# A change to a kernel

A Trainium2 kernel in raw Bass. Each change is traced through the code before it is run; then its result is given, and at the end why.

## The inputs

From the reference program:

~~~python
D_MODEL = 1024
BATCH = 1
SEQ = 1024
DEPTH = 1
ATTN_HEADS = 8
KV_HEADS = 2
Q_PER_KV = ATTN_HEADS // KV_HEADS
HEAD_DIM = 64
D_ATTN = ATTN_HEADS * HEAD_DIM
D_KV = KV_HEADS * HEAD_DIM
WINDOW = 128
BLOCK = 128
NUM_BUCKETS = 32
MAX_DISTANCE = 128
D_SSM = 512
SSM_GROUP = 16
N_SSM_GROUPS = D_SSM // SSM_GROUP
SSM_STATE = 64
N_DIRS = 2
N_BRANCHES = 2
EPS = 1e-6
NEG_INF = -1e30
D_IN = D_ATTN + 2 * D_KV + D_ATTN + 2 * D_SSM + N_BRANCHES * D_MODEL
SPLITS = (D_ATTN,
          D_ATTN + D_KV,
          D_ATTN + 2 * D_KV,
          2 * D_ATTN + 2 * D_KV,
          2 * D_ATTN + 2 * D_KV + D_SSM,
          2 * D_ATTN + 2 * D_KV + 2 * D_SSM)
GRID_W = 64
CTX_LEN = 256
D_RWKV = 512
D_CONV = 512
RWKV_HEAD = 64
RWKV_HEADS = D_RWKV // RWKV_HEAD
CONV_WIDTH = 3
LORA_W = 64
LORA_A = 64
LORA_G = 128
N_EXPERTS = 16
EC_CAPACITY = 2
D_EXPERT = 1024
NORM_EPS = 1e-6
GN_EPS = 64e-5
RWKV_COLS = 3 * D_RWKV + LORA_W + LORA_A + LORA_G
CONV_COLS = 3 * D_CONV
def setup_inputs(seed=0):
    out = dict(first_inputs(seed))
    for name, value in second_inputs(seed + 1).items():
        if name != "x":
            out[name + "_2"] = value
    return out
def setup_inputs(seed=0):
    import zlib
    import numpy as np
    out = dict(_drawn_inputs(seed))
    spreads = {}
    factors = {'norm_gain': 8.0,
     'b_gate': 8.0,
     'attn_sink': 8.0,
     'rel_bias_table': 2.845,
     'ssm_a_re': 64.0,
     'ssm_a_im': 40.56,
     'ssm_log_dt': 40.432,
     'ssm_b_re': 54.728,
     'ssm_b_im': 53.576,
     'ssm_c_re': 53.4,
     'ssm_c_im': 53.264,
     'b_glu': 8.0,
     'ctx_2': 16.882,
     'c_ctx_2': 23.427,
     'norm1_g_2': 5.202,
     'norm2_g_2': 35.408,
     'w_lora_up_2': 64.0,
     'a0_2': 2.703,
     'k_k_2': 43.808,
     'k_a_2': 4.899,
     'gn_g_2': 180.909,
     'gn_b_2': 200.0,
     'final_g_2': 7.427,
     'w0_2': 3.311}
    for name, (base, spread) in spreads.items():
        noise = np.random.default_rng([zlib.crc32(name.encode()), seed]).standard_normal(out[name].shape)
        drawn = base * np.exp(spread * noise) if base else spread * noise
        out[name] = __import__('jax').numpy.asarray(drawn.astype(out[name].dtype))
    for name, factor in factors.items():
        out[name] = (out[name] * factor).astype(out[name].dtype)
    return out
~~~

## The kernel

This version passes the check below. Parts that the changes do not touch are left out, as marked.

~~~python
import concourse.bass as bass
from concourse import mybir
from concourse.alu_op_type import AluOpType as ALU
from contextlib import ExitStack
f32 = mybir.dt.float32
u32 = mybir.dt.uint32
ACT = mybir.ActivationFunctionType
AX = mybir.AxisListType
ds = bass.ds
P = 128
S = 1024
D = 1024
# ... lines 13 to 15 left out
HD, PAIRS = 64, 4
NEG = -1e30
PJ_Q, PJ_K, PJ_V, PJ_ZA, PJ_ZS, PJ_N = 0, 4, 5, 6, 10, 14
GC, GN, ST = 16, 32, 64
CT = 8
# ... lines 21 to 39 left out
def spread(ap, axis, n):
    ap = ap.unsqueeze(axis)
    shape = list(ap.shape)
    shape[axis] = n
    return ap.to_broadcast(shape)
# ... lines 45 to 54 left out
    def sb(self, name, shape, dt=f32):
        return self.ctx.enter_context(self.nc.sbuf_tensor(f"{self.name}_{name}", shape, dt))
# ... lines 57 to 70 left out
def norm_transpose(nc, name, T, src, blocks, hT, col0, gain, shift):
    with Phase(nc, name) as ph:
        xt = ph.sb("xt", [P, 2, D])
# ... lines 74 to 76 left out
        tmp = ph.sb("tmp", [P, KD, P])
# ... lines 78 to 82 left out
        with nc.Block() as block:
# ... lines 84 to 93 left out
            def _(act):
                with act.Fori(0, blocks // 2) as j:
                    for s in range(2):
                        act.wait_ge(x_loaded[s], 16 * j + 16)
                        nc.scalar.activation(sq[:], xt[:, s, :], ACT.Square, accum_out=ss[:, 0:1]).then_inc(summed, 1)
# ... lines 99 to 101 left out
            def _(dve):
                with dve.Fori(0, blocks // 2) as j:
                    for s in range(2):
# ... lines 105 to 110 left out
                        nc.vector.tensor_scalar(xn[:], xt[:, s, :], ss[:, 3:4], None, ALU.mult).then_inc(normed, 1)
                        dve.wait_ge(transposed, b + 1)
                        g = spread(gain, 2, P)
                        dst = hT[:, :, ds(b * P + col0, P)]
# ... lines 115 to 118 left out
                        if shift is not None:
                            dve.wait_ge(scaled, 2 * b + 2)
                            nc.vector.tensor_tensor(dst, tmp[:], spread(shift, 2, P), ALU.add).then_inc(evacuated, 1)
# ... lines 122 to 128 left out
def project(nc, name, T, w_dram, blocks, hT, halves, evacuate):
    with Phase(nc, name) as ph:
# ... lines 131 to 136 left out
        with nc.Block() as block:
# ... lines 138 to 158 left out
            def _(act):
                act.sem_inc(evacuated[0], 2)
                with act.Fori(0, blocks // 2) as j:
                    for s in range(2):
                        act.wait_ge(summed[0], 2 * j + s + 1)
                        nc.scalar.activation(evacuate[:, ds(2 * j + s, 1), halves[0][0]:halves[0][1]],
                                             acc[:, 2 * s:2 * s + 1, :], ACT.Copy).then_inc(evacuated[0], 1)
# ... lines 166 to 173 left out
def project_u(nc, T, w_dram, hT, uc):
    with Phase(nc, "pu") as ph:
# ... lines 176 to 179 left out
        with nc.Block() as block:
# ... lines 181 to 194 left out
            def _(act):
                for t in range(CT):
                    act.wait_ge(summed, t + 1)
                    nc.scalar.activation(uc[:, :, :, t, :].rearrange("p a g c -> p (a g) c"),
                                         acc[:, t % 4, :].rearrange("p (g c) -> p g c", c=GC), ACT.Copy).then_inc(evacuated, 1)
def silu_in_place(nc, pj, first, count):
    with Phase(nc, "silu") as ph:
        done = ph.sem("done")
        with nc.Block() as block:
            @block.scalar
            def _(act):
                for b in range(first, first + count):
                    nc.scalar.activation(pj[:, b, :], pj[:, b, :], ACT.Silu).then_inc(done, 1)
# ... lines 208 to 243 left out
def attention(nc, T, pj, bias, sinks):
    with Phase(nc, "attn") as ph:
        kv = ph.sb("kv", [P, 2, (NB + 2) * P])
        qst = ph.sb("qst", [P, PAIRS, P])
        kst = ph.sb("kst", [P, 3 * P])
# ... lines 249 to 260 left out
        turned, pT_act, pT_dve, summed, gated, own = (
            ph.sem(n) for n in ("turned", "pT_act", "pT_dve", "summed", "gated", "own"))
# ... lines 263 to 268 left out
        with nc.Block() as block:
# ... lines 270 to 275 left out
            def _(act):
                act.wait_ge(padded, 3)
                def body(n):
# ... lines 279 to 282 left out
                    nc.scalar.activation(kst[:].unsqueeze(1), kv[:, 0:1, ds(n * P, 3 * P)], ACT.Copy).then_inc(staged, 1)
                    nc.scalar.activation(vst[:].unsqueeze(1), kv[:, 1:2, ds(n * P, 3 * P)], ACT.Copy).then_inc(staged, 1)
                    act.wait_ge(v_turned, n + 1)
                    nc.scalar.activation(vrow[:], pV[:, 0:3 * P].rearrange("p (j c) -> p j c", c=P), ACT.Copy).then_inc(v_ready, 1)
                    for g in range(2):
# ... lines 288 to 294 left out
                        act.wait_ge(turned, it + 1)
                        nc.scalar.activation(pT[:, 0:2, :], pP[:, 0:2, :], ACT.Copy).then_inc(pT_act, 1)
                blocks(act, body)
            @block.tensor
            def _(pe):
                def body(n):
# ... lines 301 to 306 left out
                    for g in range(2):
                        it = 2 * n + g
                        half = slice(g * HD, g * HD + HD)
# ... lines 310 to 316 left out
                        last.then_inc(turned, 1)
# ... lines 318 to 325 left out
            def _(dve):
                def body(n):
                    edge = n if isinstance(n, int) else None
                    for g in range(2):
# ... lines 330 to 349 left out
                        nc.vector.tensor_tensor(sc[:], sc[:], spread(rec, 2, 3 * P), ALU.mult).then_inc(probs, 1)
                        me.end()
                        dve.wait_ge(turned, it + 1)
                        nc.vector.tensor_copy(pT[:, 2, :], pP[:, 2, :]).then_inc(pT_dve, 1)
                        dve.wait_ge(summed, it + 1)
                        half = slice(g * HD, g * HD + HD)
                        z = pj[half, PJ_ZA:PJ_ZA + PAIRS, ds(n * P, P)]
                        nc.vector.tensor_tensor(z, pV[half, :].rearrange("p (h q) -> p h q", q=P), z, ALU.mult).then_inc(gated, 1)
                blocks(dve, body)
def s5(nc, T, uc, I, yT):
    DG = 2 * GP
    with Phase(nc, "s5") as ph:
# ... lines 362 to 394 left out
        with nc.Block() as block:
# ... lines 396 to 431 left out
            def _(act):
                with act.Fori(0, PASSES) as a:
# ... lines 434 to 440 left out
                    nc.scalar.activation(um[:].rearrange("p g n -> p (g n)").rearrange("p (b x) -> p b x", b=2), pB[:], ACT.Copy).then_inc(q["u_ready"], 1)
                    act.wait_ge(q["v_turned"], a + 1)
                    nc.scalar.activation(v[:].rearrange("p r d n -> p (r d n)").rearrange("p (b x) -> p b x", b=4), pA[:], ACT.Copy).then_inc(q["v_ready"], 1)
# ... lines 444 to 500 left out
            def _(dve):
# ... lines 502 to 506 left out
                with dve.Fori(0, PASSES) as a:
# ... lines 508 to 580 left out
                    for r in range(2):
                        p0, p1 = spread(vw[:, 0], 3, GC), spread(vw[:, 1], 3, GC)
                        b0, b1 = spread(bb[:, r], 2, CT), spread(bb[:, 1 - r], 2, CT)
                        tmp = st1[:, 0].rearrange("p (d t c) -> p d t c", t=CT, c=GC)
                        me.step(V.tensor_tensor(bv[:, r], b0, p0, ALU.mult))
                        me.step(V.tensor_tensor(tmp, b1, p1, ALU.mult))
                        V.tensor_tensor(bv[:, r], bv[:, r], tmp, ALU.add if r else ALU.subtract).then_inc(q["bv_ready"], 1)
# ... lines 588 to 637 left out
def glu(nc, wglu, bglu, yT, pj):
    with Phase(nc, "glu") as ph:
# ... lines 640 to 642 left out
        w_loaded, summed, sig, gated, done = (ph.sem(n) for n in ("w_loaded", "summed", "sig", "gated", "done"))
        todo = [(e, h) for e in range(4) for h in range(2)]
        with nc.Block() as block:
# ... lines 646 to 666 left out
            def _(dve):
                for n, (e, h) in enumerate(todo):
                    hs = slice(h * 512, (h + 1) * 512)
                    dve.wait_ge(sig, n + 1)
                    nc.vector.tensor_tensor(sg[:, n % 2, :], sg[:, n % 2, :], yT[:, e, hs], ALU.mult).then_inc(done, 1)
                    dve.wait_ge(done, n + 1)
                    z = pj[:, PJ_ZS + e, hs]
                    nc.vector.tensor_tensor(z, sg[:, n % 2, :], z, ALU.mult).then_inc(gated, 1)
def merge(nc, w_dram, bg, hT, pj, merged):
    KW = 2 * KD + 8
    with Phase(nc, "merge") as ph:
# ... lines 678 to 681 left out
        w_free, summed, sig, weighed, done = (ph.sem(n) for n in ("w_free", "summed", "sig", "weighed", "done"))
        passed = ph.sem("passed")
        with nc.Block() as block:
# ... lines 685 to 691 left out
            def _(pe):
                pe.sem_inc(w_free, 2)
                with pe.Fori(0, KD // 2) as j:
                    for s in range(2):
                        pe.wait_ge(w_loaded[s], 16 * j + 16)
                        for h in range(2):
                            hs = slice(h * 512, (h + 1) * 512)
                            pe.wait_ge(done, 2 * (2 * j + s) + h + 1)
# ... lines 700 to 719 left out
            def _(dve):
                dve.sem_inc(done, 2)
                with dve.Fori(0, KD) as b:
                    for h in range(2):
# ... lines 724 to 728 left out
                        nc.vector.tensor_tensor(merged[:, ds(b, 1), h * 512:(h + 1) * 512], sg[:, h, 0:1, :], sg[:, h, 1:2, :], ALU.add).then_inc(done, 1)
def out_norm(nc, name, parts, w_dram, x_dram, gate, gain, y_dram):
    with Phase(nc, name) as ph:
# ... lines 732 to 734 left out
        xt = ph.sb("xt", [P, D])
# ... lines 736 to 742 left out
        with nc.Block() as block:
            @block.sync
            def _(sp):
                sp.dma_start(w[:], w_dram).then_inc(q["w_loaded"], 16)
                sp.dma_start(row[:], (gate if gate is not None else gain).to_broadcast([P, D])).then_inc(q["w_loaded"], 16)
                with sp.Fori(0, NB) as b:
                    sp.wait_ge(q["added"], b + 1)
                    sp.dma_start(xt[:], x_dram[ds(b * P, P), :]).then_inc(q["x_loaded"], 16)
# ... lines 751 to 764 left out
            def _(act):
                act.sem_inc(q["stored"], 16)
                act.sem_inc(q["summed"], 1)
                with act.Fori(0, NB) as b:
                    act.wait_ge(q["summed"], b + 1)
                    k = 0
                    for t, n in parts:
                        nc.scalar.activation(stage[:, k:k + n, :], t[:, :, ds(b * P, P)], ACT.Copy).then_inc(q["staged"], 1)
# ... lines 773 to 779 left out
            def _(dve):
                dve.sem_inc(q["added"], 1)
                with dve.Fori(0, NB) as b:
# ... lines 783 to 786 left out
                    if gate is not None:
                        nc.vector.tensor_tensor(y[:], a, row[:], ALU.mult).then_inc(q["gated"], 1)
                        dve.wait_ge(q["gated"], b + 1)
                        nc.vector.tensor_tensor(y[:], y[:], xt[:], ALU.add).then_inc(q["added"], 1)
                        dve.wait_ge(q["added"], b + 2)
                        dve.sem_inc(q["ready"], 1)
                    else:
                        nc.vector.tensor_tensor(y[:], a, xt[:], ALU.add).then_inc(q["added"], 1)
# ... lines 795 to 831 left out
CTX = 256
# ... lines 833 to 836 left out
HP = 4
CK = 64
NCK = TOK // CK
CTX_CK = CTX // CK
GN_EPS = 64e-5
def modulation(nc, T, I, mod_dram, modc):
    N = 6 * D // 512
    with Phase(nc, "ada") as ph:
# ... lines 845 to 851 left out
        c_loaded, c_ready, w_free, summed, added, turned, stored, done = (
            ph.sem(n) for n in ("c_loaded", "c_ready", "w_free", "summed", "added", "turned", "stored", "done"))
        with nc.Block() as block:
# ... lines 855 to 870 left out
            def _(pe):
# ... lines 872 to 883 left out
                last.then_inc(turned, 1)
            @block.vector
            def _(dve):
# ... lines 887 to 892 left out
                dve.wait_ge(turned, 1)
                nc.vector.tensor_copy(modc[:], pc[:]).then_inc(done, 1)
# ... lines 895 to 905 left out
def shifted_projection(nc, w_dram, hT, mu, cls, pT):
    with Phase(nc, "sp") as ph:
# ... lines 908 to 915 left out
        with nc.Block() as block:
# ... lines 917 to 936 left out
            def _(act):
                act.sem_inc(copied, 2)
                with act.Fori(0, RW_N // 2) as j:
                    for s in range(2):
                        act.wait_ge(summed, 2 * j + s + 1)
                        act.wait_ge(mixed, 2 * j + s + 1)
                        nc.scalar.activation(raw[:, s, 0:CTX], acc[:, 3 * s, 0:CTX], ACT.Copy).then_inc(own, 1)
                        nc.scalar.activation(raw[:, s, CTX:TOK], acc[:, 3 * s + 1:3 * s + 3, :].rearrange("p c n -> p (c n)"), ACT.Copy).then_inc(own, 1)
# ... lines 945 to 980 left out
def short_convolution(nc, w_dram, hT, taps, bx_dram):
    with Phase(nc, "cv") as ph:
# ... lines 983 to 992 left out
        with nc.Block() as block:
# ... lines 994 to 1022 left out
            def _(act):
                with act.Fori(0, 4) as b:
                    act.wait_ge(summed, b + 1)
                    act.wait_ge(ready, b + 1)
                    nc.scalar.activation(bc[:], acc[:, 0:4, :].rearrange("p (a c) n -> p a (c n)", a=2), ACT.Copy).then_inc(copied, 1)
# ... lines 1028 to 1051 left out
def rwkv_prepare(nc, T, I, pT, nkk, asum, ac_dram, bonus_dram):
    cuts = [(0, 512), (512, 1024), (1024, TOK)]
    with Phase(nc, "rp") as ph:
# ... lines 1055 to 1067 left out
        with nc.Block() as block:
            @block.sync
            def _(sp):
                for dst, src in ((lora[:], I["lora"]), (wa0[:], I["wa0"]), (kcols[:], I["kcols"]), (restart[:], I["restart"].to_broadcast([P, TOK]))):
                    sp.dma_start(dst, src).then_inc(q["loaded"], 16)
# ... lines 1073 to 1104 left out
            def _(pe):
# ... lines 1106 to 1116 left out
                for i in range(2 * HP):
# ... lines 1118 to 1121 left out
                    for half, first in ((slice(0, 64), 0), (slice(64, P), 3)):
                        for c, (a, e) in enumerate(cuts):
                            last = nc.tensor.matmul(acc[:, first + c, 0:e - a], lora[half, d, b * P:(b + 1) * P], pT[half, LB, a:e], start=True, stop=True)
# ... lines 1125 to 1134 left out
            def _(dve):
# ... lines 1136 to 1155 left out
                for d in range(2):
# ... lines 1157 to 1176 left out
                    for b in range(HP):
                        av = ac[:, CTX_CK:, 0, b, :]
# ... lines 1179 to 1185 left out
                for n in range(2 * HP):
                    b, h = n // 2, n % 2
                    x = slice(CTX + h * 512, CTX + (h + 1) * 512)
# ... lines 1189 to 1196 left out
def rwkv_chunks(nc, T, I, pT, nkk, ac_dram, y):
    LEVELS = 5
    with Phase(nc, "rc") as ph:
        q, t = [], []
        ka = ph.sb("ka", [P, HP])
        names = ("loaded", "decays", "stk", "bd", "v_staged", "m_done", "v_done", "rows_done", "rows_act", "lt_ready", "lab_done",
                 "x_ready", "t1_done", "t1_ready", "xp_done", "x_next", "v_stk", "v_bd", "g_done", "g_stk", "u_done", "u_stk", "u_bd",
                 "y_done", "y_added", "s_done", "s_bd", "state", "own", "lr_ready")
        ka_loaded, cleared = ph.sem("ka_loaded"), ph.sem("cleared")
# ... lines 1206 to 1224 stand in the diff
            with eng.Fori(CTX_CK, NCK) as i:
                body(i, lambda d: (i * CK) if d == 0 else (TOK - CK + CTX - i * CK),
                     lambda d: (i * CK - CTX) if d == 0 else (TOK - CK - i * CK))
        def chunk_of(d, i, ctx):
            if d == 0:
                return i
            return (CTX_CK - 1 - i) if ctx else (NCK - 1 + CTX_CK - i)
        passed = ph.sem("passed")
        with nc.Block() as block:
            @block.sync
            def _(sp):
                sp.dma_start(ka[:], I["kcols"][:, 1, :]).then_inc(ka_loaded, 16)
                def body(i, at, out):
                    for d in range(2):
                        sp.wait_ge(q[d]["state"], i + 1)
                        hold(sp, passed)
                        sp.dma_start(t[d]["ac"][:], ac_dram[d, ds(chunk_of(d, i, out is None), 1)].rearrange("o p a h t -> (o p) a h t")).then_inc(q[d]["loaded"], 16)
                run(sp, body)
            @block.scalar
            def _(act):
                A = nc.scalar
                def body(i, at, out):
                    for d in range(2):
                        b, s = t[d], q[d]
                        act.wait_ge(s["loaded"], 16 * i + 16)
                        A.activation(b["e_out"][:], b["ac"][:, 2], ACT.Exp).then_inc(s["decays"], 1)
                        A.activation(b["e_neg"][:], b["ac"][:, 1], ACT.Exp, scale=-1.0).then_inc(s["decays"], 1)
# ... lines 1252 to 1264 stand in the diff
                        A.activation(b["gs"][:], b["ps"][3][:, 2:4, :].rearrange("p a (h t) -> p (a h) t", t=CK), ACT.Copy).then_inc(s["g_stk"], 1)
# ... lines 1266 to 1280 stand in the diff
                    for d in range(2):
                        b, s = t[d], q[d]
                        pool.wait_ge(s["state"], i + 1)
                        hold(pool, passed)
# ... lines 1285 to 1307 stand in the diff
                        b, s = t[d], q[d]
                        me = Own(dve, s["own"], i, OWN)
                        own.append(me)
                        tk = ds(at(d), CK)
                        kb, rb, nk = pT[:, KB:KB + HP, tk], pT[:, RB:RB + HP, tk], nkk[:, :, tk]
                        a = b["ac"][:, 0]
                        dve.wait_ge(s["state"], i + 1)
                        dve.wait_ge(s["loaded"], 16 * i + 16)
                        hold(dve, passed)
                        me.mark(V.tensor_tensor(b["bst"][:], nk, a, ALU.mult))
                        me.mark(V.scalar_tensor_tensor(b["tmp"][:], a, -1.0, spread(ka[:], 2, CK), ALU.add, ALU.mult))
                        dve.wait_ge(s["decays"], 3 * i + 3)
                        me.mark(V.tensor_tensor(b["ar"][:, :, 0:CK], nk, b["e_out"][:], ALU.mult))
                        me.step(V.tensor_tensor(b["ar"][:, :, CK:], rb, b["e_in"][:], ALU.mult))
                        me.mark(V.scalar_tensor_tensor(b["bst"][:], b["bst"][:], -1.0, b["e_neg"][:], ALU.mult, ALU.mult))
                        me.step(V.scalar_tensor_tensor(b["kst"][:], b["tmp"][:], 1.0, kb, ALU.add, ALU.mult))
                        V.tensor_tensor(b["kst"][:], b["kst"][:], b["e_neg"][:], ALU.mult).then_inc(s["stk"], 1)
                        me.end()
                    for d in range(2):
# ... lines 1327 to 1330 left out
                        V.tensor_tensor(bd(b["ltbd"][:]), spread(pm[:, :, 0:CK], 2, 2), mask4(strict[:]), ALU.mult).then_inc(s["lt_ready"], 1)
                        V.tensor_tensor(bd(b["lakbd"][:]), spread(pk[:, :, 0:CK], 2, 2), mask4(strict[:]), ALU.mult).then_inc(s["lr_ready"], 1)
                        V.tensor_tensor(b["lrb"][:], pm[:, :, CK:], spread(incl[:], 1, HP), ALU.mult).then_inc(s["lr_ready"], 1)
                        V.tensor_tensor(b["lrk"][:], pk[:, :, CK:], spread(incl[:], 1, HP), ALU.mult).then_inc(s["lr_ready"], 1)
                        dve.wait_ge(s["lt_ready"], i + 1)
                        V.tensor_tensor(b["xt"][:], b["ltbd"][:], spread(T.level[1 - d][0][:], 1, HP), ALU.mult).then_inc(s["x_ready"], 1)
                        dve.wait_ge(s["x_ready"], 4 * i + 1)
                        V.tensor_tensor(b["xt"][:], b["xt"][:], spread(ident[:], 1, HP), ALU.add).then_inc(s["x_ready"], 1)
                    for d in range(2):
                        b, s = t[d], q[d]
                        dve.wait_ge(s["lab_done"], i + 1)
                        V.tensor_tensor(b["x"][:], b["ps"][2][:], spread(T.level[d][0][:], 1, HP), ALU.mult).then_inc(s["x_ready"], 1)
                        dve.wait_ge(s["x_ready"], 4 * i + 3)
                        V.tensor_tensor(b["x"][:], b["x"][:], spread(ident[:], 1, HP), ALU.add).then_inc(s["x_ready"], 1)
                    for l in range(LEVELS):
# ... lines 1346 to 1358 stand in the diff
                            dve.wait_ge(s["y_done"], i - CTX_CK + 1)
                            if d:
                                dve.wait_ge(q[0]["y_added"], i - CTX_CK + 1)
                            hold(dve, passed)
                            yv = y[:, :, ds(out(d), CK)]
                            V.tensor_tensor(yv, b["ps"][0][:, 0:2, :].rearrange("p a (h t) -> p (a h) t", t=CK), yv, ALU.add).then_inc(s["y_added"], 1)
                            if d:
                                dve.wait_ge(s["y_added"], i - CTX_CK + 1)
                        dve.wait_ge(s["s_done"], i + 1)
                        V.tensor_tensor(b["tmp"][:], b["ps"][1][:, 0:2, :].rearrange("p a (h t) -> p (a h) t", t=CK), b["s"][:], ALU.add).then_inc(s["sum"], 1)
                        dve.wait_ge(s["sum"], i + 1)
                        end = b["e_in"][:, :, CK - 1:CK] if d == 0 else b["e_in"][:, :, 0:1]
                        V.tensor_tensor(b["s"][:], b["tmp"][:], end.to_broadcast([P, HP, CK]), ALU.mult).then_inc(s["state"], 1)
                for d in range(2):
                    q[d]["sum"] = ph.sem(f"sum{d}")
                run(dve, body)
            @block.tensor
            def _(pe):
                M, TR = nc.tensor.matmul, nc.tensor.transpose
                def small(ps, first):
                    return ps[:, first:first + 2, :].rearrange("p a (h t) -> p (a h) t", t=CK)
                def body(i, at, out):
                    for d in range(2):
# ... lines 1382 to 1388 stand in the diff
                            last = M(ps[1][:, h, :], b["kbd"][:, h, :], b["ar"][:, h, :], start=True, stop=True)
                        last.then_inc(s["m_done"], 1)
                        for h in range(HP):
                            TR(ps[2][:, h, :], b["bbd"][:, h, :], ident[:])
                        for h in range(HP):
                            last = TR(ps[3][:, h, :], b["kbd"][:, h, :], ident[:])
                        last.then_inc(s["rows_done"], 1)
                    for d in range(2):
                        b, s = t[d], q[d]
                        ps = b["ps"]
                        pe.wait_ge(s["v_staged"], i + 1)
# ... lines 1400 to 1408 stand in the diff
                            last = TR(ps[2][:, h, :], b["ltbd"][:, h, :], ident[:])
                        last.then_inc(s["lab_done"], 1)
                    for l in range(LEVELS):
                        for d in range(2):
                            b, s = t[d], q[d]
                            ps = b["ps"]
                            if l == 0:
                                pe.wait_ge(s["x_ready"], 4 * i + 4)
                                pe.wait_ge(s["lr_ready"], 3 * i + 3)
# ... lines 1418 to 1424 stand in the diff
                            ps = b["ps"]
# ... lines 1426 to 1434 stand in the diff
                        ps = b["ps"]
                        pe.wait_ge(s["v_stk"], i + 1)
                        for h in range(HP):
                            M(small(ps[3], 2)[:, h, :], b["lakbd"][:, h, :], b["vs"][:, h, :], start=True, stop=False)
                            last = M(small(ps[3], 2)[:, h, :], b["abd"][:, h, :], b["s"][:, h, :], start=False, stop=True)
                        last.then_inc(s["g_done"], 1)
                    for d in range(2):
                        b, s = t[d], q[d]
                        ps = b["ps"]
                        pe.wait_ge(s["g_stk"], i + 1)
                        pe.wait_ge(s["x_next"], (2 * LEVELS - 1) * (i + 1))
                        for h in range(HP):
                            last = M(small(ps[3], 0)[:, h, :], b["xt"][:, h, :], b["gs"][:, h, :], start=True, stop=True)
                        last.then_inc(s["u_done"], 1)
                    for d in range(2):
                        b, s = t[d], q[d]
                        ps = b["ps"]
                        pe.wait_ge(s["u_stk"], i + 1)
                        for h in range(HP):
# ... lines 1454 to 1461 stand in the diff
                                M(o, b["ubd"][:, h, :], b["lrb"][:, h, :], start=True, stop=False)
                                M(o, b["vbd"][:, h, :], b["lrk"][:, h, :], start=False, stop=False)
                                last2 = M(o, b["sbd"][:, h, :], b["ar"][:, h, CK:], start=False, stop=True)
                            last2.then_inc(s["y_done"], 1)
                            pe.wait_ge(s["y_done"], i - CTX_CK + 1)
                            pe.sem_inc(s["s_done"], 1)
                        else:
                            last.then_inc(s["s_done"], 1)
                run(pe, body)
def rwkv_output(nc, T, I, pT, y, bonus_dram, bx_dram, aT, bT):
    with Phase(nc, "ro") as ph:
# ... lines 1473 to 1476 left out
        names = ("loaded", "mean", "centred", "squares", "var", "varp", "root", "own", "gate", "done")
        q = {n: ph.sem(n) for n in names}
        todo = [(b, h) for b in range(HP) for h in range(2)]
        with nc.Block() as block:
            @block.sync
            def _(sp):
                for dst, src in ((gup[:], I["g_up"]), (cols[:], I["gn_cols"]), (bT[:], bx_dram), (aT[:], bonus_dram)):
                    sp.dma_start(dst, src).then_inc(q["loaded"], 16)
            @block.tensor
            def _(pe):
                pe.wait_ge(q["loaded"], 64)
                for n, (b, h) in enumerate(todo):
                    s, hs = n % 2, slice(h * 512, (h + 1) * 512)
                    if n >= 2:
                        pe.wait_ge(q["done"], n - 1)
# ... lines 1492 to 1501 left out
            def _(dve):
# ... lines 1503 to 1505 left out
                for n, (b, h) in enumerate(todo):
                    s, hs = n % 2, slice(h * 512, (h + 1) * 512)
# ... lines 1508 to 1518 left out
                    V.tensor_tensor(aT[:, b, hs], acc[:, s, 2, :], t[:, s, 0, :], ALU.mult).then_inc(q["done"], 1)
def second_mixer(nc, I, T, xmid, x2, mod_dram, ab):
# ... lines 1521 to 1523 left out
    with Phase(nc, "b2") as b2:
        names = ["ones_bd", "mean_bd", "blockmask"] + [f"{k}{d}" for d in range(2) for k in ("strict",)]
        sq = {n: b2.sb(n, [P, P]) for n in names}
        T.ones_bd, T.mean_bd, T.blockmask = sq["ones_bd"], sq["mean_bd"], sq["blockmask"]
        T.strict = [sq["strict0"], sq["strict1"]]
        T.incl = [b2.sb(f"incl{d}", [P, CK]) for d in range(2)]
        T.level = [[b2.sb(f"level{d}{l}", [P, P]) for l in range(6)] for d in range(2)]
        loads = [(sq[n][:], I["squares"][i]) for i, n in enumerate(names)]
        loads += [(T.level[d][l][:], I["levels"][d, l]) for d in range(2) for l in range(6)]
# ... lines 1533 to 1563 left out
def route(nc, T, I, x2, xn_dram, ab, chosen, weight):
    with Phase(nc, "rt") as ph:
        xt = ph.sb("xt", [P, 2, D])
        xn = ph.sb("xn", [P, 2, D])
        sq = ph.sb("sq", [P, D])
        tmp = ph.sb("tmp", [P, KD, P])
# ... lines 1570 to 1593 left out
        with nc.Block() as block:
            @block.sync
            def _(sp):
                for dst, src in ((rw[:], I["router_w"]), (tokens[:], I["token_numbers"]), (slots[:], I["slot_numbers"].to_broadcast([P, CAP]))):
                    sp.dma_start(dst, src).then_inc(q["loaded"], 16)
                with sp.Fori(0, NB // 2) as j:
                    for s in range(2):
                        b = 2 * j + s
                        sp.wait_ge(q["normed"], b + 1)
                        sp.dma_start(xt[:, s, :], x2[ds(b * P, P), :]).then_inc(x_loaded[s], 16)
            @block.scalar
            def _(act):
                for s in range(2):
                    act.sem_inc(xn_stored[s], 16)
                with act.Fori(0, NB // 2) as j:
                    for s in range(2):
                        b = 2 * j + s
                        act.wait_ge(x_loaded[s], 16 * j + 16)
                        nc.scalar.activation(sq[:], xt[:, s, :], ACT.Square, accum_out=st[:, 0:1]).then_inc(q["summed"], 1)
# ... lines 1613 to 1621 left out
            def _(pe):
                pe.wait_ge(q["loaded"], 48)
                pe.sem_inc(q["picked"], 2)
                with pe.Fori(0, NB // 2) as j:
                    for s in range(2):
                        b = 2 * j + s
                        pe.wait_ge(q["normed"], b + 3)
                        for k in range(KD):
                            last = nc.tensor.transpose(pt[:, k, :], xn[:, s, k * P:(k + 1) * P], T.ident[:])
# ... lines 1631 to 1652 left out
            def _(dve):
# ... lines 1654 to 1656 left out
                with dve.Fori(0, NB // 2) as j:
                    for s in range(2):
# ... lines 1659 to 1665 left out
                        V.tensor_scalar(xn[:, s, :], xt[:, s, :], st[:, 3:4], None, ALU.mult).then_inc(q["normed"], 1)
# ... lines 1667 to 1671 left out
                        V.tensor_tensor(hT[:], tmp[:], spread(ab[:, 5], 2, P), ALU.add).then_inc(q["hT_ready"], 1)
# ... lines 1673 to 1692 left out
                with dve.Fori(0, NE // 2) as j:
                    for s in range(2):
                        x = 2 * j + s
                        dve.wait_ge(q["picked"], x + 1)
                        V.tensor_tensor(sel[:, s], spread(slots[:], 1, NB), placeT[:, :, ds(x, 1)].to_broadcast([P, NB, CAP]), ALU.is_equal).then_inc(q["marked"], 1)
# ... lines 1698 to 1700 left out
def experts(nc, T, I, xn_dram, x2, gate_row, ab, chosen, weight):
    HK = KD // 2
    with Phase(nc, "ex") as ph:
        w = ph.sb("w", [P, PARTS, HK, D])
        xs = ph.sb("xs", [P, D])
        tmp = ph.sb("tmp", [P, KD, P])
# ... lines 1707 to 1714 left out
        G = ph.ps("G", [P, KD, P])
# ... lines 1716 to 1724 left out
        with nc.Block() as block:
            @block.sync
            def _(sp):
                sp.dma_start(row[:], gate_row.to_broadcast([P, D])).then_inc(q["row_loaded"], 16)
                for p, (src, h) in enumerate(parts):
                    sp.dma_start(w[:, p], src[0, :, h * HK:(h + 1) * HK, :]).then_inc(w_loaded[p], 16)
                with sp.Fori(1, NE) as x:
                    for p, (src, h) in enumerate(parts):
                        sp.wait_ge(q["used"], PARTS * x + p + 1 - PARTS)
                        sp.dma_start(w[:, p], src[ds(x, 1), :, h * HK:(h + 1) * HK, :].rearrange("o p k f -> (o p) k f")).then_inc(w_loaded[p], 16)
# ... lines 1735 to 1786 left out
            def _(act):
                act.sem_inc(q["hidT_ready"], 2)
                with act.Fori(0, NE) as x:
                    act.wait_ge(q["used"], PARTS * x + 2)
                    nc.scalar.activation(hid[:], G[:].rearrange("p k f -> p (k f)"), ACT.Silu).then_inc(q["silu_done"], 1)
                    act.wait_ge(q["hT_done"], x + 1)
                    for h in range(2):
                        k = slice(4 * h, 4 * h + 4)
                        nc.scalar.activation(hidT[:, k, :], G[:, k, :], ACT.Copy).then_inc(q["hidT_ready"], 1)
            @block.vector
            def _(dve):
                V = nc.vector
                dve.sem_inc(q["o_ready"], 1)
                def columns_ready(n):
                    dve.wait_ge(q["xT_done"], n)
                    for h in range(2):
                        k = slice(4 * h, 4 * h + 4)
                        V.tensor_tensor(tmp[:, k, :], X[:, k, :], spread(ab[:, 4, k], 2, P), ALU.mult).then_inc(q["scaled"], 1)
                    dve.wait_ge(q["scaled"], 2 * n)
                    V.tensor_tensor(xsT[:], tmp[:], spread(ab[:, 5], 2, P), ALU.add).then_inc(q["xsT_ready"], 1)
# ... lines 1807 to 1872 left out
    I = A
    T = Constants()
    with Phase(nc, "all") as top:
        T.ident = top.sb("ident", [P, P])
# ... lines 1877 to 1896 left out
def bucket_rows():
    import numpy as np
    rel = np.arange(-2 * P + 1, 2 * P + P)
    half, exact, far = 16, 8, 128
# ... lines 1901 to 1971 left out
def kernel(**inputs):
# ... lines 1973 to 1977 left out
    A = {n: nc.dram_tensor(f"in_{n}", a.shape, f32, kind="ExternalInput").ap() for n, a in arrays.items()}
# ... lines 1979 to 1982 left out
~~~

## The check

Each version is built for the chip and then run in the instruction-level simulator with its race detector on. The run must end, and the outputs must be finite and agree with the reference within bounds. A version can fail by a data race, a semaphore race, a deadlock, NaN or inf, wrong values, a read of memory that it has not written, or a refusal by the build. The simulator fills memory that was never written with NaN and refuses most reads of bytes that still belong to an earlier tile. The race detector takes semaphore waits and drains, with what follows from them, as order. Queue order serves between TensorE's matmuls and transposes, except in the row-tile case below; on another engine it does not order a compute instruction's write after an earlier compute instruction's read, whatever the distance. It also counts as data races, when nothing orders them, two engines on one PSUM bank and 32-partition quadrant, reads included; two matmuls from different row tiles of one tiling mode into one bank and quadrant; and two Pool instructions in which different Q7 cores both read or both write the same 16 partitions, the cores being counted from each operand's start partition. A wait on an engine's compute instruction covers its earlier compute instructions. Most reads of SBUF or PSUM bytes last written under another tensor's name are refused, padding included.

## Change 1, to the kernel above

~~~diff
--- before.py
+++ after.py
@@ -1206,19 +1206,33 @@
         for d in range(2):
             q.append({n: ph.sem(f"{n}{d}") for n in names})
             b = {}
-            for n in ("ar", "abd", "bbd", "kbd", "browsbd", "krowsbd", "ltbd", "lakbd", "x", "xt", "t1", "vbd", "ubd", "sbd"):
+            for n in ("ar", "abd", "bbd", "kbd", "ltbd", "lakbd", "x", "xt", "vbd", "ubd", "sbd"):
                 b[n] = ph.sb(f"{n}{d}", [P, HP, P])
-            for n in ("e_in", "e_out", "e_neg", "bst", "kst", "lrb", "lrk", "vin", "vs", "gs", "us", "s", "tmp"):
+            for n in ("e_in", "e_out", "e_neg", "bst", "kst", "lrb", "lrk", "vin", "s", "tmp"):
                 b[n] = ph.sb(f"{n}{d}", [P, HP, CK])
+            b["browsbd"], b["krowsbd"] = b["bbd"], b["kbd"]
+            b["vs"], b["gs"], b["us"] = b["e_out"], b["bst"], b["kst"]
+            b["t1"] = [ph.sb(f"t1{d}{l}", [P, HP, P]) for l in range(LEVELS)]
             b["ac"] = ph.sb(f"ac{d}", [P, 3, HP, CK])
             b["ps"] = [ph.ps(f"ps{d}{i}", [P, HP, P]) for i in range(4)]
             t.append(b)
         blockmask, ident = T.blockmask, T.ident
         OWN = 6
+        CLEARED = 2 * (6 + LEVELS) + 1
         def bd(v):
             return v.rearrange("p h (e t) -> p h e t", e=2)
         def mask4(m):
             return spread(m.rearrange("p (e t) -> p e t", e=2), 1, HP)
+        def columns_of(m, d, l, turned):
+            n = 2 << l
+            which = d if not turned else 1 - d
+            if len(m.shape) == 3:
+                return m.rearrange("p h (b e n) -> p h b e n", e=2, n=n)[:, :, :, which, :]
+            return m.rearrange("p (b e n) -> p b e n", e=2, n=n)[:, :, which, :]
+        def packed(ps, l):
+            return ps[:, :, 0:CK].rearrange("p h (b n) -> p h b n", n=2 << l)
+        def diagonal(m, e):
+            return m[e * CK:(e + 1) * CK, :, e * CK:(e + 1) * CK]
         def run(eng, body):
             with eng.Fori(0, CTX_CK) as i:
                 body(i, lambda d: (i * CK) if d == 0 else (CTX - CK - i * CK), None)
@@ -1252,13 +1266,23 @@
                         A.activation(b["e_in"][:], b["ac"][:, 1], ACT.Exp).then_inc(s["decays"], 1)
                     for d in range(2):
                         b, s = t[d], q[d]
+                        act.wait_ge(s["stk"], i + 1)
+                        for dst, src in (("bbd", b["bst"][:]), ("kbd", b["kst"][:]), ("abd", b["ar"][:, :, 0:CK])):
+                            for e in range(2):
+                                A.activation(diagonal(b[dst], e), src[e * CK:(e + 1) * CK], ACT.Copy).then_inc(s["bd"], 1)
+                    for d in range(2):
+                        b, s = t[d], q[d]
                         act.wait_ge(s["rows_done"], i + 1)
                         A.activation(b["browsbd"][:], b["ps"][2][:], ACT.Copy).then_inc(s["rows_act"], 1)
                         A.activation(b["krowsbd"][:], b["ps"][3][:], ACT.Copy).then_inc(s["rows_act"], 1)
                     for d in range(2):
                         b, s = t[d], q[d]
                         act.wait_ge(s["v_done"], i + 1)
-                        A.activation(b["vs"][:], b["ps"][3][:, 0:2, :].rearrange("p a (h t) -> p (a h) t", t=CK), ACT.Copy).then_inc(s["v_stk"], 1)
+                        turned = b["ps"][3][:, 0:2, :].rearrange("p a (h t) -> p (a h) t", t=CK)
+                        if out is not None:
+                            for e in range(2):
+                                A.activation(diagonal(b["vbd"], e), turned[e * CK:(e + 1) * CK], ACT.Copy).then_inc(s["v_bd"], 1)
+                        A.activation(b["vs"][:], turned, ACT.Copy).then_inc(s["v_stk"], 1)
                     for d in range(2):
                         b, s = t[d], q[d]
                         act.wait_ge(s["g_done"], i + 1)
@@ -1266,15 +1290,23 @@
                     for d in range(2):
                         b, s = t[d], q[d]
                         act.wait_ge(s["u_done"], i + 1)
-                        A.activation(b["us"][:], b["ps"][3][:, 0:2, :].rearrange("p a (h t) -> p (a h) t", t=CK), ACT.Copy).then_inc(s["u_stk"], 1)
+                        turned = b["ps"][3][:, 0:2, :].rearrange("p a (h t) -> p (a h) t", t=CK)
+                        A.activation(b["us"][:], turned, ACT.Copy).then_inc(s["u_stk"], 1)
+                        if out is not None:
+                            for e in range(2):
+                                A.activation(diagonal(b["ubd"], e), turned[e * CK:(e + 1) * CK], ACT.Copy).then_inc(s["u_bd"], 1)
                 run(act, body)
             @block.gpsimd
             def _(pool):
                 G = nc.gpsimd
                 for d in range(2):
                     G.memset(t[d]["s"][:], 0.0).then_inc(cleared, 1)
+                    for m in ("abd", "bbd", "kbd", "vbd", "ubd"):
+                        G.memset(t[d][m][:], 0.0).then_inc(cleared, 1)
+                    for l in range(LEVELS):
+                        G.memset(t[d]["t1"][l][:], 0.0).then_inc(cleared, 1)
                 G.memset(y[:], 0.0).then_inc(cleared, 1)
-                pool.wait_ge(cleared, 3)
+                pool.wait_ge(cleared, CLEARED)
                 for d in range(2):
                     pool.sem_inc(q[d]["state"], 1)
                 def body(i, at, out):
@@ -1285,23 +1317,12 @@
                         G.tensor_copy(b["vin"][:], pT[:, VB:VB + HP, ds(at(d), CK)]).then_inc(s["v_staged"], 1)
                         if out is not None:
                             G.tensor_tensor(bd(b["sbd"][:]), spread(b["s"][:], 2, 2), mask4(blockmask[:]), ALU.mult).then_inc(s["s_bd"], 1)
-                    for d in range(2):
-                        b, s = t[d], q[d]
-                        pool.wait_ge(s["stk"], i + 1)
-                        for dst, src in (("abd", b["ar"][:, :, 0:CK]), ("bbd", b["bst"][:]), ("kbd", b["kst"][:])):
-                            G.tensor_tensor(bd(b[dst][:]), spread(src, 2, 2), mask4(blockmask[:]), ALU.mult).then_inc(s["bd"], 1)
-                    if out is not None:
-                        for stk, name, done in (("vs", "v_stk", "v_bd"), ("us", "u_stk", "u_bd")):
-                            for d in range(2):
-                                b, s = t[d], q[d]
-                                pool.wait_ge(s[name], i + 1)
-                                G.tensor_tensor(bd(b[name[0] + "bd"][:]), spread(b[stk][:], 2, 2), mask4(blockmask[:]), ALU.mult).then_inc(s[done], 1)
                 run(pool, body)
             @block.vector
             def _(dve):
                 V = nc.vector
                 dve.wait_ge(ka_loaded, 16)
-                dve.wait_ge(cleared, 3)
+                dve.wait_ge(cleared, CLEARED)
                 def body(i, at, out):
                     own = []
                     for d in range(2):
@@ -1346,13 +1367,13 @@
                         for d in range(2):
                             b, s = t[d], q[d]
                             dve.wait_ge(s["t1_done"], LEVELS * i + l + 1)
-                            V.tensor_tensor(b["t1"][:], b["ps"][0][:], spread(T.level[d][l + 1][:], 1, HP), ALU.mult).then_inc(s["t1_ready"], 1)
+                            V.tensor_tensor(columns_of(b["t1"][l][:], d, l, False), packed(b["ps"][0], l), spread(columns_of(T.level[d][l + 1][:], d, l, False), 1, HP), ALU.mult).then_inc(s["t1_ready"], 1)
                         for d in range(2):
                             b, s = t[d], q[d]
                             dve.wait_ge(s["xp_done"], LEVELS * i + l + 1)
                             if l < LEVELS - 1:
-                                V.tensor_tensor(b["x"][:], b["ps"][1][:], b["x"][:], ALU.add).then_inc(s["x_next"], 1)
-                            V.tensor_tensor(b["xt"][:], b["ps"][2][:], b["xt"][:], ALU.add).then_inc(s["x_next"], 1)
+                                V.tensor_tensor(columns_of(b["x"][:], d, l, False), packed(b["ps"][1], l), columns_of(b["x"][:], d, l, False), ALU.add).then_inc(s["x_next"], 1)
+                            V.tensor_tensor(columns_of(b["xt"][:], d, l, True), packed(b["ps"][2], l), columns_of(b["xt"][:], d, l, True), ALU.add).then_inc(s["x_next"], 1)
                     for d in range(2):
                         b, s = t[d], q[d]
                         if out is not None:
@@ -1382,7 +1403,7 @@
                         b, s = t[d], q[d]
                         ps = b["ps"]
                         pe.wait_ge(s["stk"], i + 1)
-                        pe.wait_ge(s["bd"], 3 * i + 3)
+                        pe.wait_ge(s["bd"], 6 * i + 6)
                         for h in range(HP):
                             M(ps[0][:, h, :], b["bbd"][:, h, :], b["ar"][:, h, :], start=True, stop=True)
                         for h in range(HP):
@@ -1400,9 +1421,9 @@
                         pe.wait_ge(s["rows_act"], 2 * i + 2)
                         hold(pe, passed)
                         for e in range(2):
-                            half = slice(e * CK, (e + 1) * CK)
+                            rows = slice(e * CK, (e + 1) * CK)
                             for h in range(HP):
-                                last = M(small(ps[3], 0)[half, h, :], b["vin"][half, h, :], ident[half, half], start=True, stop=True)
+                                last = M(small(ps[3], 0)[rows, h, :], b["vin"][rows, h, :], ident[rows, rows], start=True, stop=True)
                         last.then_inc(s["v_done"], 1)
                         pe.wait_ge(s["lt_ready"], i + 1)
                         for h in range(HP):
@@ -1418,7 +1439,7 @@
                             else:
                                 pe.wait_ge(s["x_next"], (2 * LEVELS - 1) * i + 2 * l)
                             for h in range(HP):
-                                last = M(ps[0][:, h, :], b["ltbd"][:, h, :], b["x"][:, h, :], start=True, stop=True)
+                                last = M(ps[0][:, h, 0:CK], b["ltbd"][:, h, :], columns_of(b["x"][:, h, :], d, l, False), start=True, stop=True)
                             last.then_inc(s["t1_done"], 1)
                         for d in range(2):
                             b, s = t[d], q[d]
@@ -1426,9 +1447,9 @@
                             pe.wait_ge(s["t1_ready"], LEVELS * i + l + 1)
                             if l < LEVELS - 1:
                                 for h in range(HP):
-                                    M(ps[1][:, h, :], b["xt"][:, h, :], b["t1"][:, h, :], start=True, stop=True)
+                                    M(ps[1][:, h, 0:CK], b["xt"][:, h, :], columns_of(b["t1"][l][:, h, :], d, l, False), start=True, stop=True)
                             for h in range(HP):
-                                last = M(ps[2][:, h, :], b["t1"][:, h, :], b["xt"][:, h, :], start=True, stop=True)
+                                last = M(ps[2][:, h, 0:CK], b["t1"][l][:, h, :], columns_of(b["xt"][:, h, :], d, l, True), start=True, stop=True)
                             last.then_inc(s["xp_done"], 1)
                     for d in range(2):
                         b, s = t[d], q[d]
@@ -1454,8 +1475,8 @@
                             M(small(ps[1], 0)[:, h, :], b["browsbd"][:, h, :], b["us"][:, h, :], start=True, stop=False)
                             last = M(small(ps[1], 0)[:, h, :], b["krowsbd"][:, h, :], b["vs"][:, h, :], start=False, stop=True)
                         if out is not None:
-                            pe.wait_ge(s["v_bd"], i - CTX_CK + 1)
-                            pe.wait_ge(s["u_bd"], i - CTX_CK + 1)
+                            pe.wait_ge(s["v_bd"], 2 * (i - CTX_CK) + 2)
+                            pe.wait_ge(s["u_bd"], 2 * (i - CTX_CK) + 2)
                             pe.wait_ge(s["s_bd"], i - CTX_CK + 1)
                             for h in range(HP):
                                 o = small(ps[0], 0)[:, h, :]
~~~

### Trace

1. Hunks in order.
 - Allocation: `browsbd`/`krowsbd` become `bbd`/`kbd`; `vs`, `gs`, `us` become `e_out`, `bst`, `kst`; `t1` becomes five tiles per direction. `CLEARED`, `columns_of`, `packed`, `diagonal` are added.
 - ACT: six diagonal-block copies per direction (`bd`), two `vbd` copies before `vs`, two `ubd` copies after `us`.
 - Pool: memsets of five block tiles and the `t1` tiles; the block-diagonal products into those five block tiles are removed.
 - DVE: waits `CLEARED`; `t1`, `x`, `xt` updates touch only half the columns.
 - PE: `bd` threshold 6i+6; a rename `half` to `rows`; matmuls of 64 columns into `ps[0..2]`; `v_bd`/`u_bd` thresholds 2(i-CTX_CK)+2.

2. Space. Before, per direction: 14×2 KiB + 13×1 KiB = 41 KiB. After: 11×2 + 10×1 + 5×2 = 42 KiB. Growth is 2048 bytes over both directions. The bytes that can be named:
 - `rc`: 2×43008 + 2×3072 (`ac`) + 16 (`ka`) = 92176.
 - `pT`, if 14 blocks of 1280 fp32: 71680. `nkk`: 20480. `y`: 16384.
 - Masks: 2560 + 512 + 6144 = 9216. `ident`: 512.
 The sum is 210448, against about 208 KiB usable by the Trainium skill's SBUF page, leaving about 2,400. Lines 1877 to 1896 and 1533 to 1563 are left out, so the full total and the true shape of `pT` cannot be settled. `ab`, if it is six groups of KD columns, is 192 bytes. No overflow is shown; a residual risk stays.

3. Cleared count. Per direction: `s` 1, five block tiles, five `t1` tiles = 11; two directions 22; `y` makes 23. `CLEARED = 2 * (6 + 5) + 1 = 23`. Pool and DVE wait 23. ACT writes `diagonal(b["bbd"], e)` only after `stk`, which DVE gives after its wait, so the memsets precede ACT's writes. `sbd` is written in full by Pool before it is read, so needing no memset is consistent.

4. Does the diagonal copy equal the old product? Old: column block e is `src` times `blockmask`, kept where the partition half is e. New: rows 64e..64e+63, columns 64e..64e+63 receive `src` of those rows; the rest is zero from the memset. ACT's operands start at partitions 0 or 64 on both sides, shapes [64, 4, 64]. The values agree.

5. `browsbd` over `bbd`. Is a transpose input overwritten too early? ACT waits `rows_done` i+1, given on the last transpose of `kbd`; the earlier transposes and the `m` matmuls precede it on PE. What ACT writes is the transpose of a block-diagonal tile: off-diagonal zeros are written back as zeros. PE reads it in the state product after `rows_act` 2i+2. At trip i+1, ACT rewrites the diagonals after `stk` i+2, which follows DVE's `wait_ge(s["state"], ...)`, hence `s_done`, hence those matmuls. Closed. `abd`, read in the `g` product, has the same chain.

6. `vs` over `e_out`. DVE reads `e_out` in the `ar` product before `stk`; ACT waited `stk` before it can reach the `vs` copy. The next `Exp` into `e_out` waits `loaded` 16i+16 only. The sync queue issues that load after `state` i+1, which DVE raises after `s_done`; the `vs` reads on PE are before it. In output trips `s_done` is raised after the `y_done` wait. Closed.

7. `gs` over `bst`, `us` over `kst`. ACT itself now reads these for `bbd`/`kbd` and later writes them, and queue order alone is not order on ACT. Chain: each copy raises `bd`; PE waits 6i+6 before the first matmul; `rows_done` follows and ACT waits it. So the writes are ordered after the reads. DVE's in-place writes are all before `stk`. The next DVE write of `bst` waits `state`, after PE's `gs` and `us` reads. Closed.

8. Bank `ps[3]`. PE's `g` writes columns 2:4 of the bank that ACT reads at 0:2. It waits `v_stk`; the two `vbd` copies stand before the `vs` copy, so that wait covers them. For `u` the order is reversed: `us` raises `u_stk`, then two `ubd` copies still read `ps[3]`. What does PE write after `u_stk`? `ps[1]`, then after `u_bd` the output into `ps[0]`. The next write of `ps[3]` is a transpose in the next trip, after `state`, which follows `y_done` and so `u_bd`. No collision.

9. Thresholds. First output trip i=CTX_CK=4: `v_bd` and `u_bd` need 2, and two copies each give 2. Last i=19: 32, after 16 output trips. `bd`: first 6, i=7 needs 48, last 120. One engine feeds each. All match.

10. Deadlock? ACT's `bd` waits `stk`, which needs only `decays`, issued earlier on ACT for both directions. PE needs `bd`, then gives `rows_done`, then `v_done`. PE gives both directions' `u_done` before waiting `u_bd`. No removed Pool wait was anyone's only source. No cycle.

11. Column algebra. `ltbd` is the transposed L, so `M(ps[0], ltbd, x)` is L·x. Level l+1 joins blocks of n=2<<l: 2 at l=0 (b=32), 8 at l=2 (b=8), 32 at l=4 (b=2); b·n=64=CK each time. If L is lower triangular at d=0, the masked product has non-zero columns in even blocks, `which=0`; at d=1 odd blocks. `x` gains X·T1 with the same columns. `xt` gains T1ᵀ·Xᵀ, whose columns are T1's rows: the other block, `1 - d`. `columns_of(..., True)` selects that. The mask contents are left out, but `xt` starting from `level[1 - d]` fits transposed masks per direction. Skipped columns of `t1[l]` stay zero because each level owns its tile, with l fixing the columns written. Closed, on that orientation.

12. Order inside levels. PE at l waits x_next 9i+2l (l=4: 9i+8), DVE waits `xp_done` before changing columns PE read. DVE reading `x` columns last written at level l-1 is ordered through `x_next`, PE and `t1_done`/`xp_done`. A `t1[l]` rewrite at the next trip follows `state`. `ps[0]`, `ps[1]`, `ps[2]` are read by DVE at columns 0:64 per head, exactly what was just written. Closed.

13. Legality. DVE operands have [P, 4, b, n]: three free dims, as in `bd(b["ltbd"][:])`; one PSUM input each. The matmul moving operand is [P, b, n] against an output [P, 64] with equal counts; the moving data is in SBUF with partition in dim 0. How the builder compares such shapes is not printed. Each output is 64 columns within one bank, each a start-and-stop group, so clearing bits harms no open partial sum.

14. Forecast: no fault found. The riskiest new access is the ACT overwrite of `bst`/`kst` and `bbd`/`kbd` through aliases, closed by `act.wait_ge(s["rows_done"], i + 1)` after PE's `bd` wait, and by `state` into the next trip. What remains is the tight SBUF total and the unprinted matmul shape rule. A pass is expected.

Verdict before the run: it passes the check (chance of passing: 84 in 100).

### Result

The version passed the check.

## Why change 1 passed

A near version failed with a data race:

~~~text
PsumBankConflict: PSUM bank conflict (core 0): PE WRITE(rc_ps03) and the earlier Activation READ(rc_ps03) both use PSUM bank 3, partitions 0-31, and nothing orders them: the earlier instruction is Activation instruction #517 and engine PE is only synchronized with Activation instructions through #516.
Prior Instruction I-4842 : ACT Activation out=[dt.float32@rc_vbd0_set:[[512, 64], [128, 4], [1, 64]]] in=[dt.float32@rc_ps03_set:[[512, 64], [1, 256]], 0, 1, 0] func=ActivationFunctionType.Copy  update:S[rc_v_bd0]++1
[cut]
~~~

From that version to this one:

~~~diff
--- before.py
+++ after.py
@@ -1280,8 +1280,8 @@
                         act.wait_ge(s["v_done"], i + 1)
                         turned = b["ps"][3][:, 0:2, :].rearrange("p a (h t) -> p (a h) t", t=CK)
-                        A.activation(b["vs"][:], turned, ACT.Copy).then_inc(s["v_stk"], 1)
                         if out is not None:
                             for e in range(2):
                                 A.activation(diagonal(b["vbd"], e), turned[e * CK:(e + 1) * CK], ACT.Copy).then_inc(s["v_bd"], 1)
+                        A.activation(b["vs"][:], turned, ACT.Copy).then_inc(s["v_stk"], 1)
                     for d in range(2):
                         b, s = t[d], q[d]
~~~

The easiest place to break is PSUM tensor `ps[3]`. Its turned `v` columns now feed three ACT reads in an output trip: two `vbd` copies and the `vs` copy.

PE next writes that bank in the `g` product, into `small(ps[3], 2)`, after only `pe.wait_ge(s["v_stk"], i + 1)`. Different columns do not help, because the conflict counts by bank and quadrant. `v_stk` is raised by the `vs` copy, and by the check's rule a wait on an engine's compute instruction covers its earlier compute instructions. Both `vbd` copies stand before it, so one wait covers all three.

The near version issued `vs` first. Its message names an ACT read of `rc_ps03` into `rc_vbd0` (#517), while PE is synchronized only through #516, likely the `vs` copy. The PE write is likely the `g` product, since the message's PE instruction is cut. The later `pe.wait_ge(s["v_bd"], 2 * (i - CTX_CK) + 2)` stands after that write, too late to protect it.

The `ubd` copies may follow `us`: after `u_stk`, PE writes `ps[1]`, then waits `u_bd` and writes `ps[0]`. It returns to `ps[3]` only next trip, behind `stk`, which follows `state` and so `s_done`.

The trace in hindsight. The forecast was right. No step's conclusion is found false; step 10 says that `stk` needs only `decays`, but DVE also waits `state` and `loaded` before it, which leaves its conclusion standing. Step 8 decided it: it noted that the two `vbd` copies stand before `vs`, so the `v_stk` wait covers them, and it gave the reason the reversed order is safe for `us`. Step 14 nevertheless ranked the `bst`/`kst` and `bbd`/`kbd` aliases as riskiest; the near run points to step 8's bank.

Recounted: 23 for `CLEARED`, 2048 bytes of growth, `bd` at 48 and 120, and 32 for `v_bd` agree, with i=19 resting on `TOK`, left out.

Step 2 assumed the shapes of `pT` and `nkk`; step 11 assumed the mask orientation; step 13 left the builder's shape comparison open. The pass settles the fit, the values and the build's acceptance for this check; nothing on the chip was run.

To carry over. When a change adds a read of a PSUM bank beside an existing copy on the same engine, check that the increment the bank's next writer waits for sits on the last of those reads or on a later compute instruction of that engine, or that other waits or a drain order them before that write, even when the writer uses other columns.
